# A change to a kernel

A Trainium2 kernel in Tile. Each change is traced through the code before it is run; then its result is given, and at the end why.

## The inputs

From the reference program:

~~~python
D_MODEL = 1024
BATCH = 1
SEQ = 1024
DEPTH = 1
GRID_W = 64
N_HEADS = 8
HEAD_DIM = 64
ATTN_W = N_HEADS * HEAD_DIM
NA_WIN_H = 8
NA_WIN_W = 16
SSM_W = 512
SSM_GROUP = 16
SSM_GROUPS = SSM_W // SSM_GROUP
SSM_STATE = 64
N_DIR = 2
DT_MIN = 1e-3
DT_MAX = 1e-1
LAMBDA_RE_MAX = -1e-4
N_BRANCH = 2
IN_COLS = 3 * ATTN_W + SSM_W + N_BRANCH * D_MODEL
D_FF = 2816
PLE_DIM = 256
RMS_EPS = 1e-6
kernel_name = "hybrid_natten_s5_macaron_block"
~~~

The reference program's inputs, by name, type and shape:

~~~text
x: float32 [1, 1024, 1024]
p: float32 [1, 1, 1024, 256]
ffn1_norm: float32 [1, 1024]
ffn1_w_gate: float32 [1, 1024, 2816]
ffn1_w_up: float32 [1, 1024, 2816]
ffn1_w_down: float32 [1, 2816, 1024]
mix_norm: float32 [1, 1024]
w_in: float32 [1, 1024, 4096]
na_rpb: float32 [1, 8, 15, 31]
ssm_lam_re: float32 [1, 2, 32, 64]
ssm_lam_im: float32 [1, 2, 32, 64]
ssm_log_dt: float32 [1, 2, 32]
ssm_b_re: float32 [1, 2, 32, 64, 16]
ssm_b_im: float32 [1, 2, 32, 64, 16]
ssm_c_re: float32 [1, 2, 32, 16, 64]
ssm_c_im: float32 [1, 2, 32, 16, 64]
ssm_d: float32 [1, 512]
ssm_glu_w: float32 [1, 512, 512]
ssm_glu_b: float32 [1, 512]
w_attn_out: float32 [1, 512, 1024]
w_ssm_out: float32 [1, 512, 1024]
w_out: float32 [1, 1024, 1024]
ffn2_norm: float32 [1, 1024]
ffn2_w_gate: float32 [1, 1024, 2816]
ffn2_w_up: float32 [1, 1024, 2816]
ffn2_w_down: float32 [1, 2816, 1024]
ple_norm: float32 [1, 1024]
ple_w_gate: float32 [1, 1024, 1024]
ple_w_proj: float32 [1, 256, 1024]
final_norm: float32 [1024]
~~~

## The kernel

This version passes the check below. Parts that the changes do not touch are left out, as marked.

~~~python
import math
from contextlib import ExitStack, nullcontext
import concourse.bass as bass
import concourse.tile as tile
from concourse import mybir
from concourse._compat import with_exitstack
F32 = mybir.dt.float32
F32R = mybir.dt.float32r
I32 = mybir.dt.int32
AF = mybir.ActivationFunctionType
ALU = mybir.AluOpType
PSUM = bass.MemoryType.PSUM
DRAM = bass.MemoryType.DRAM
P = 128
SEQ = 1024
HT = 512
NF = 22
NK = 8
NH = 8
GRID = 64
L = 8
NCH = SEQ // L
NPAIR = 16
NPD = 32
XP = 2 * (NCH + 1)
XR = NPAIR * XP
KC0 = (0, 8, 24, 40)
KNC = (24, 32, 32, 24)
# ... lines 29 to 34 left out
PRI = 300
@with_exitstack
def encoder_block(ctx, tc, I, out):
    nc = tc.nc
    V, A, G, T = nc.vector, nc.scalar, nc.gpsimd, nc.tensor
    sb = ctx.enter_context(tc.tile_pool(name="sb", bufs=1))
    ps = ctx.enter_context(tc.tile_pool(name="ps", bufs=8, space=PSUM))
    dr = ctx.enter_context(tc.tile_pool(name="dr", bufs=1, space=DRAM))
# ... lines 43 to 49 left out
    def tl(tag, bufs, shape, dt=F32, name=None):
        return sb.tile(shape, dt, tag=tag, bufs=bufs, name=name or tag)
    NX = 56
    def tx(name, dt=F32R):
        return tl("x", NX, [P, HT], dt, name)
    cur = {"hid": (sb, "x", NX)}
    def at(kind, shape, dt, name):
        pool, tag, bufs = cur[kind]
        return pool.tile(list(shape), dt, tag=tag, bufs=bufs, name=name)
    def tst(name="st"):
        return at("st", [P, 1024], F32, name)
    def tw(name, shape=(P, 1024), dt=F32R):
        return at("w", shape, dt, name)
    def thid(name, shape=(P, HT), dt=F32R):
        return at("hid", shape, dt, name)
    def tmp(name, shape=(P, HT), dt=F32):
        return at("tmp", shape, dt, name)
    def tmq(name, shape=(P, HT)):
        return at("tmp", shape, F32, name)
    def bank(name):
        return ps.tile([P, HT], F32, tag="ps", name=name)
    def dtile(name, shape):
        return dr.tile(list(shape), F32, name=name)
    gains = const("gains", [P, 5, NK])
    nc.scalar.dma_start(gains, I["gains"])
    V.tensor_scalar(gains, gains, -0.5, None, ALU.mult)
    ones = const("ones", [P, P])
    V.memset(ones, 1.0 / SEQ)
    eps = const("eps", [P, 2])
    dummy = eps[:, 1:2]
    eps = eps[:, 0:1]
    V.memset(eps, 1.0e-6)
    A.activation(dummy, eps, AF.Copy)
# ... lines 83 to 99 stand in the diff
    side = {"gen": None, "wait": 0}
    def start(gen):
        side["gen"], side["wait"] = gen, next(gen, None)
        if side["wait"] is None:
            side["gen"] = None
    def tick():
        if side["gen"] is None:
            return
        side["wait"] -= 1
        if side["wait"] <= 0:
            gen, side["gen"] = side["gen"], None
            w = next(gen, None)
            if w is not None:
                side["gen"], side["wait"] = gen, w
    def force():
        side["wait"] = 0
        tick()
    def drain():
        gen, side["gen"] = side["gen"], None
        if gen is not None:
            for _ in gen:
                pass
    def split(hi, lo, src, eng=V):
        A.copy(hi, src)
        return eng.tensor_tensor(lo, src, hi.bitcast(F32), ALU.subtract)
    def ksl(k):
        return slice(k * P, (k + 1) * P)
    def loadw2(src, eng=V):
        st = tst("wst")
        nc.sync.dma_start(st, src)
        hi, lo = tw("wh"), tw("wl")
        split(hi, lo, st, eng)
        return hi, lo
    def loadw(src, eng=V):
        hi, lo = loadw2(src, eng)
        return [(hi[:, ksl(k)], lo[:, ksl(k)]) for k in range(NK)]
    def loadh(src, st_kind="tmp", w_kind="w", eng=V):
        res = []
        for i in range(2):
            st = at(st_kind, [P, HT], F32, "wsh")
            nc.sync.dma_start(st, src[:, i * HT:(i + 1) * HT])
            hi, lo = at(w_kind, [P, HT], F32R, "whh"), at(w_kind, [P, HT], F32R, "whl")
            split(hi, lo, st, eng)
            res += [(hi[:, ksl(k)], lo[:, ksl(k)]) for k in range(4)]
        return res
    def mm3(o, w, x, first, last, more=False):
        (wh, wl), (xh, xl) = w, x
        T.matmul(o, lhsT=wh, rhs=xh, start=first, stop=False, skip_group_check=more)
        T.matmul(o, lhsT=wh, rhs=xl, start=False, stop=False, skip_group_check=more)
        T.matmul(o, lhsT=wl, rhs=xh, start=False, stop=last, skip_group_check=more)
    def hsl(t):
        return slice(t * HT, (t + 1) * HT)
    whole = {}
    def new_h():
        hb = whole["hb"] = tl("h", 1, [P, 2 * XR], F32, "hbuf")
        whole["h"] = hb[:, 0:2 * NK * HT].rearrange("p (j t c) -> p j t c", t=2, c=HT)
        return [[hb[:, (2 * j + t) * HT:(2 * j + t + 1) * HT] for t in range(2)] for j in range(NK)]
# ... lines 157 to 160 left out
        A.activation(r, m, AF.Abs_reciprocal_sqrt, bias=eps)
# ... lines 162 to 164 left out
    class Norm:
        def __init__(self, h, t, acc=None, rs=None):
            self.h, self.t, self.acc, self.rest, self.n = h, t, None, None, HT
# ... lines 168 to 176 left out
        def square(self, j, eng):
# ... lines 178 to 182 left out
            self.more.append(sq)
        def bring(self, j, last):
            if self.acc is None:
                self.acc = bank("ms")[:, 0:self.n]
            sq = tmq("sq", [P, self.n])
            A.activation(sq, self.h[j][self.t], AF.Square)
            T.matmul(self.acc, lhsT=ones, rhs=sq, start=self.rest is None, stop=last)
            self.rest = sq
        def stat(self, r=None, summed=False):
            if summed:
                m = self.acc
            else:
                m = bank("ms")[:, 0:self.n]
                sums = [self.acc] + self.more
                for i, sq in enumerate(sums):
                    T.matmul(m, lhsT=ones, rhs=sq, start=i == 0, stop=i == len(sums) - 1)
# ... lines 199 to 202 left out
        def apply(self, gi, res, every):
            for j in range(NK):
# ... lines 205 to 207 left out
                hi, lo = tx("xh"), tx("xl")
                split(hi, lo, xn)
                res.append((hi, lo))
                yield every
    def halves(h, gi, store=None):
# ... lines 213 to 223 left out
        def second(wait, every):
# ... lines 225 to 228 left out
        return xn, done, first, second
# ... lines 230 to 237 left out
    A7 = ("a12", "a11", "s1", "s2", "s4", "s3", "a22")
    ACC7 = "ZXYXYXX"
    NEW7 = (True, True, True, False, False, False, False)
    class Seven:
        def __init__(self, h, gi, up=None):
            self.h, self.gi, self.plain = h, gi, up is not None
            self.ops = {name: [] for name in ("a21",) + A7}
            self.last = []
            if self.plain:
                self.sq = [thid("sq", dt=F32) for _ in range(NK)]
                self.blk = [[None] * 4 for _ in range(2)]
                for n in (1, 3, 0, 2):
                    for g in range(2):
                        self.blk[g][n] = at("hid", [P, HT], F32, "wblk")
                self.acc, self.rs, self.q = ([up.tile([P, HT], F32, name=n + str(t)) for t in range(2)] for n in ("acc", "rs", "q"))
                self.xg = [[tw("xg", [P, HT], F32) for _ in range(NK)], [tmp("xg") for _ in range(NK)]]
                return
            self.blk = [[at("hid", [P, HT], F32, "wblk") for _ in range(4)] for _ in range(2)]
            self.lo = [tx("wl") for _ in range(4)]
            self.nn = [Norm(h, t, thid("acc", dt=F32), thid("rs", dt=F32)) for t in range(2)]
            self.a21 = [(tx("xh"), tx("xl")) for _ in range(4)]
# ... lines 259 to 264 left out
        def stat(self, t):
            m = bank("ms")
            T.matmul(m, lhsT=ones, rhs=self.acc[t], start=True, stop=True)
# ... lines 268 to 270 left out
        def early(self):
            yield 10
            self.stat(0)
            for j in range(NK):
                self.gain(j, 1)
            yield 2
            for j in range(NK):
                self.scale(j, 0)
            yield 6
            for j in range(NK):
                self.add(j, 1)
            yield 2
            for k in range(4):
                self.put("a12", self.h[4 + k][0])
# ... lines 285 to 287 left out
            for k in range(4):
                self.put("a11", self.h[k][0])
# ... lines 290 to 298 left out
        def put(self, name, src):
            hi, lo = self.a21[len(self.ops[name])] if name == "a21" else (tx("xh"), tx("xl"))
            if self.plain:
                split(hi, lo, src)
                self.ops[name].append((hi, lo))
# ... lines 304 to 316 left out
        def second(self, wait, every):
# ... lines 318 to 326 left out
        A.activation(blk[i], blk[i], AF.Copy, scale=-1.0)
        G.dma_start(blk[i], src, accum_op=ALU.add)
    def b_operand(blk, i, src=None):
        b11, b12, b21, b22 = blk
        if src is None and i in (2, 3, 6):
# ... lines 332 to 334 left out
        hi, lo = tw("wh", [P, HT]), tw("wl", [P, HT])
        mark["ins"] = split(hi, lo, (b21, b11, b11, b11, b22, b12, b11)[i]).ins
        if src is not None and i in (1, 2, 3):
# ... lines 338 to 343 left out
    class Ffn:
# ... lines 345 to 354 left out
        def load_first(self, n, c0=0, c1=HT):
# ... lines 356 to 370 left out
        def sums(self, every):
# ... lines 372 to 383 left out
            def s1(k):
                ss.append(tmp("s12"))
                V.tensor_tensor(ss[k], h[k][1], h[k + 4][1], ALU.add)
            def s3(k):
                V.tensor_tensor(h[k][1], h[k][0], h[k][1], ALU.subtract)
            def s2(k):
# ... lines 390 to 470 left out
        def load(self, item):
            if item[0] == "C":
                return
            if item[0] == "A":
                _, p, i, g = item
# ... lines 476 to 478 left out
            _, i, j = item
# ... lines 480 to 488 left out
        def prep(self, item):
            if item[0] == "C":
                _, c, g = item
# ... lines 492 to 499 left out
            if item[0] == "A":
                _, p, i, g = item
# ... lines 502 to 505 left out
            _, i, j = item
# ... lines 507 to 524 left out
        def run_plain(self, c):
            xg = self.seven.xg[int(c[0]) - 1]
            os_ = [bank(n + c) for n in "gu"]
# ... lines 528 to 540 left out
        def run_a(self, item):
            _, p, i, g = item
# ... lines 543 to 566 left out
        def run(self):
            items = [("C", c, g) for c in C4 for g in range(2)]
# ... lines 569 to 571 left out
            for n, item in enumerate(items):
# ... lines 573 to 596 left out
                _, i, j = item
# ... lines 598 to 636 left out
    def gen_params():
# ... lines 638 to 641 left out
        lr, li, ld = prm[:, 0], prm[:, 1], prm[:, 2]
# ... lines 643 to 669 left out
        s2, c2 = c32("s2"), c32("c2")
        yield 8
        A.activation(s2, y, AF.Sin, scale=0.5)
        A.activation(c2, y, AF.Sin, scale=0.5, bias=hpi)
# ... lines 674 to 676 left out
        V.scalar_tensor_tensor(sn, s2, 2.0, c2, ALU.mult, ALU.mult)
        V.tensor_scalar(cs, cm1, 1.0, None, ALU.add)
        pw = pools["g"].tile([P, (L + 1) * 2 * NPD], F32, tag="em", bufs=1, name="pw").rearrange("p (n r g) -> p n r g", r=2, g=NPD)
# ... lines 680 to 695 left out
        fr, fi = gconst("fr", [P, NPD]), gconst("fi", [P, NPD])
# ... lines 697 to 702 left out
        V.tensor_tensor(fi, fi, t1, ALU.subtract)
        V.tensor_tensor(fi, fi, den, ALU.mult)
        yield 2
        tq = tmp("tq", [P, 4, NPD])
        n = 1
        while n < L:
            a0, a1 = pw[:, 1:n + 1, 0], pw[:, 1:n + 1, 1]
            b0 = pw[:, n:n + 1, 0].broadcast_to([P, n, NPD])
            b1 = pw[:, n:n + 1, 1].broadcast_to([P, n, NPD])
            d0, d1 = pw[:, n + 1:2 * n + 1, 0], pw[:, n + 1:2 * n + 1, 1]
            tt = tq[:, 0:n]
            V.tensor_tensor(d0, a0, b0, ALU.mult)
            V.tensor_tensor(tt, a1, b1, ALU.mult)
            V.tensor_tensor(d0, d0, tt, ALU.subtract)
            V.tensor_tensor(d1, a0, b1, ALU.mult)
            V.tensor_tensor(tt, a1, b0, ALU.mult)
            V.tensor_tensor(d1, d1, tt, ALU.add)
            n *= 2
            yield 2
        pg = gconst("pg", [P, 2, NPD, L])
        pe = gconst("pe", [P, 2, NPD, L + 1])
        w0 = pw[:, 0:1, 0, 0:1]
        for ri in range(2):
            for d in range(2):
                for tab, m, up_ in ((pe, L + 1, d == 0), (pg, L, d == 1)):
                    src = bass.AP(tensor=w0.tensor, offset=w0.offset + ri * NPD + d + (0 if up_ else (m - 1) * 2 * NPD),
                                  ap=[list(w0.ap[0]), [2, NPAIR], [2 * NPD if up_ else -2 * NPD, m]])
                    G.tensor_copy(tab[:, ri, d::2], src)
        rho = const("rho", [P, 2, 2, NPD])
        for r in range(2):
            V.tensor_copy(rho[:, 0, r], pw[:, L, 0])
        V.tensor_copy(rho[:, 1, 0], pw[:, L, 1])
        V.tensor_scalar(rho[:, 1, 1], pw[:, L, 1], -1.0, None, ALU.mult)
        gen.update(fr=fr, fi=fi, pg=pg, pe=pe, rho=rho)
        dk = gconst("dk", [32, NPAIR])
# ... lines 738 to 740 left out
        gen.update(dk=dk, dm=dm)
    bcs = {}
    def load_bc(pr):
        if pr < NPAIR:
            bcs[pr] = pools["g"].tile([P, 6, 2, 16], F32, tag="bc", bufs=1, name="bc")
            nc.sync.dma_start(bcs[pr], I["ssm_bc"][pr])
    def gen_pair(pr):
        pd = slice(2 * pr, 2 * pr + 2)
        bc = bcs.pop(pr)
        bb = pools["g"].tile([P, 3, 2, 16], F32, tag="bb", bufs=1, name="bb")
        t16 = pools["g"].tile([P, 2, 2, 16], F32, tag="t16", bufs=1, name="t16")
# ... lines 752 to 758 left out
        gm = pools["g"].tile([P, 2, 2, L, 16], F32, tag="gm", bufs=1, name="gm")
        em = pools["g"].tile([P, 2, 2, L + 1, 16], F32, tag="em", bufs=1, name="em")
        tv = tmp("tv", [P, 2, 2, L, 16])
        tg = pools["g"].tile([P, 2, 2, L + 1, 16], F32, tag="tg", bufs=1, name="tg")
        def cmul(o, t, k, n, m, c0):
# ... lines 764 to 767 left out
            first, second = c0
            G.tensor_tensor(o, pb(0), ib(first), ALU.mult)
            G.tensor_tensor(t, pb(1), ib(second), ALU.mult)
            G.tensor_tensor(o, o, t, ALU.add)
        cmul(gm, tv, "pg", L, bb, (1, 0))
        cmul(em, tg, "pe", L + 1, bc, (0, 1))
        load_bc(pr + 1)
        for g in range(2):
            ev = em[g * 64:(g + 1) * 64].rearrange("p r d n o -> p r (d n o)")[:, :, 16:16 + 2 * P]
            nc.sync.dma_start(e_d[2 * pr + g].rearrange("(r p) c -> p r c", r=2)[:, :, P:3 * P], ev)
        bd = pools["g"].tile([P, 2, 2, 32], F32, tag="bd", bufs=1, name="bd")
# ... lines 779 to 781 left out
        return lambda: gen_pair_products(pr, gm, em, bd)
    def gen_pair_products(pr, gm, em, bd):
        tp = bank("tp")
        for d in range(2):
            for ri in range(2):
                T.transpose(tp[:, (2 * d + ri) * P:(2 * d + ri + 1) * P],
                            gm[:, ri, d].rearrange("p s i -> p (s i)"), ident)
        fm = tmp("fm")
        for d in range(2):
            A.copy(fm[:, d * 256:(d + 1) * 256].rearrange("p (g r q) -> p g r q", g=2, r=2),
                   tp[:, d * 256:(d + 1) * 256].rearrange("p (r g q) -> p g r q", g=2, r=2))
        nc.scalar.dma_start(f_d[pr], fm)
        kp = bank("kp")
        for d, (o, lag) in enumerate(((128, 0), (0, 1))):
            for ri in range(2):
                T.matmul(kp[0:32, o:o + P], lhsT=bd[:, ri, d],
                         rhs=em[:, ri, d, lag:lag + L].rearrange("p n o -> p (n o)"),
                         start=(ri == 0), stop=(ri == 1))
        ka = pools["g"].tile([32, 240], F32, tag="ka", bufs=1, name="ka")
        A.copy(ka[:, 0:128], kp[0:32, 0:128])
        A.copy(ka[:, 128:240], kp[0:32, 144:256])
        V.tensor_tensor(ka[:, 112:128], ka[:, 112:128], kp[0:32, 128:144], ALU.add)
        V.scalar_tensor_tensor(ka[:, 112:128], gen["dm"], gen["dk"][:, pr:pr + 1], ka[:, 112:128], ALU.mult, ALU.add)
        for g in range(2):
            k0 = ka[g * 16:(g + 1) * 16, (L - 1) * 16:(L - 1) * 16 + 1]
            lags = bass.AP(tensor=k0.tensor, offset=k0.offset, ap=[list(k0.ap[0]), [-16, L], [1, P]])
            nc.sync.dma_start(e_d[2 * pr + g].rearrange("(s i) c -> i s c", s=L)[:, :, 0:P], lags)
    f_cm = tc.tile_pool(name="f1", bufs=1)
    fp = f_cm.__enter__()
    cur.update(tmp=(fp, "m", 18), w=(fp, "w", 12))
    up_cm = tc.tile_pool(name="up", bufs=1)
# ... lines 813 to 816 left out
    def load_x(j, t):
        nc.sync.dma_start(h[j][t], I["xT"][ksl(j), hsl(t)])
    s7 = Seven(h, 0, up)
    def gen_all():
        while "g" not in pools:
# ... lines 822 to 825 left out
        for pr in range(NPAIR):
            fin = gen_pair(pr)
            yield 25 if pr < NPAIR - 2 else 40
            fin()
            yield 4
    def store_h(m, t):
        nc.scalar.dma_start(h_d[:, (2 * m + t) * HT:(2 * m + t + 1) * HT], h[m][t])
    U = {name: [] for name in ("a21",) + A7}
# ... lines 834 to 837 left out
    def u_put(name, src):
        hi, lo = tx("xh"), tx("xl")
        split(hi, lo, src)
        U[name].append((hi, lo))
    def u_norm(j, t):
        with behind_():
            V.scalar_tensor_tensor(h[j][t], h[j][t], gains[:, 1, j:j + 1], un[t].r, ALU.mult, ALU.mult)
        u_put(("a11", "a12", "a21", "a22")[2 * t + j // 4], h[j][t])
    def u_first():
# ... lines 847 to 849 left out
        for j in range(NK):
            u_norm(j, 0)
# ... lines 852 to 856 left out
    for j in range(NK):
# ... lines 858 to 864 left out
    for j in range(NK):
        load_x(j, 1)
    for j in range(NK):
        s7.gain(j, 0)
        s7.add(j, 0)
    pools = {}
    def begun():
        order_cm.__exit__(None, None, None)
        up_cm.__exit__(None, None, None)
        pools["gp"] = tc.tile_pool(name="gp", bufs=1)
        pools["g"] = pools["gp"].__enter__()
    ffn.begun = begun
    start(chain(s7.early(), ffn.sums(1), gen_all()))
    ffn.run()
    drain()
# ... lines 880 to 889 stand in the diff
        o = bank(name)
        for k in range(NK):
            mm3(o, w[k], U[("a11", "a12", "a21", "a22")[2 * t + k // 4]][k % 4], k == 0, k == NK - 1)
# ... lines 893 to 921 stand in the diff
    def new_x():
        xt = tl("h", 1, [P, 2 * XR], F32, "X")
        x0 = xt[:, 0:1]
        X.update(t=x0.tensor, o=x0.offset, p=x0.ap[0], v=xt.rearrange("p (r g n) -> p r g n", r=2, g=NPAIR))
        for r in range(2):
            V.memset(X["v"][:, r, :, 0:1], 0.0)
# ... lines 928 to 934 stand in the diff
        for d in range(2):
            nc.sync.dma_start(fm[d], f_d[pr, :, d * 256:(d + 1) * 256])
        return load_u(pr), fm
    def inject(pr, ut, fm):
        o = bank("inj")
        for g in range(2):
            for d in range(2):
                T.matmul(o[:, (2 * g + d) * NCH:(2 * g + d + 1) * NCH], lhsT=fm[d][:, g * P:(g + 1) * P],
                         rhs=ut[:, g], start=True, stop=True)
        for g in range(2):
            for r in range(2):
                dst = X["v"][g * 64:(g + 1) * 64, r, pr, 1:1 + 2 * NCH]
                src = o[r * 64:(r + 1) * 64, g * 256:(g + 1) * 256]
                if g == r:
                    A.copy(dst, src)
                else:
                    V.tensor_copy(dst, src)
    rho4 = gen["rho"].rearrange("p k r (g d) -> p k (r g) d", d=2)
    sc = const("sc", [P, 2, 2 * NPAIR, 2])
    s0 = sc[:, 0:1, 0:1, 0:1]
    cross = bass.AP(tensor=s0.tensor, offset=s0.offset + 6 * NPAIR,
                    ap=[list(s0.ap[0]), [-2 * NPAIR, 2], [1, 2 * NPAIR]])
    cross1 = sc[:, 0].rearrange("p (r g) d -> p r (g d)", r=2)
    scan = {"c": 0}
    def scan_steps(n):
        for c in range(scan["c"], min(scan["c"] + n, NCH)):
            x0, x1 = (xap(o, [[XP, 2 * NPAIR], [257 - 2 * o, 2]]) for o in (c, c + 1))
            both = xap(c, [[0, 2], [XP, 2 * NPAIR], [257 - 2 * c, 2]])
# ... lines 963 to 966 left out
    def ssm_load(pr):
        ms = []
        for g in range(2):
            em = ta("emi")
            nc.sync.dma_start(em, e_d[2 * pr + g])
            ms.append(em.rearrange("p (a b) -> p a b", a=3))
        return ms, load_u(pr)
    def ssm_out(pr, ms, ut):
        xs = tmp("xs", [P, 2, 2, NCH])
        for g in range(2):
            for r in range(2):
                s0 = X["v"][g * 64:(g + 1) * 64, r, pr, 0:1]
                both = bass.AP(tensor=s0.tensor, offset=s0.offset, ap=[list(s0.ap[0]), [NCH + 2, 2], [1, NCH]])
                (A.copy if g == r else V.tensor_copy)(xs[r * 64:(r + 1) * 64, g], both)
        def go():
            o = bank("yo")
            for g in range(2):
                oo = o[:, g * NCH:(g + 1) * NCH]
                T.matmul(oo, lhsT=ms[g][:, 0], rhs=ut[:, g], start=True, stop=False)
                for d in range(2):
# ... lines 987 to 1018 stand in the diff
            n = 12 * TN[v]
# ... lines 1020 to 1034 stand in the diff
        V.tensor_tensor_reduce(out=sm.rearrange("p (r c) -> p r c", c=n), in0=s3,
                               in1=tab.rearrange("p (r c) -> p r c", c=n), scale=-1.0, scalar=3.0e38,
                               op0=ALU.add, op1=ALU.min, accum_out=st[:, 0:1])
        A.activation(sm, sm, AF.Exp, bias=st[:, 0:1], scale=-1.0, accum_out=st[:, 1:2])
        V.reciprocal(st[:, 2:3], st[:, 1:2])
        A.activation(sm, sm, AF.Copy, scale=st[:, 2:3])
        return sm
    def attn_turn(cb, sm):
        kp = 4 * KNC[cb]
        tp = bank("pt")
        for g in range(3):
            T.transpose(tp[0:kp, ksl(g)], sm[:, g * kp:(g + 1) * kp], ident)
        ph, pl = ta("pth", dt=F32R), ta("ptl", dt=F32R)
        A.copy(ph[0:kp], tp[0:kp, 0:384])
        V.tensor_tensor(pl[0:kp], tp[0:kp, 0:384], ph[0:kp].bitcast(F32), ALU.subtract)
        return ph, pl
    def attn_values(hd, rb, cb, O, ph, pl):
        kp = 4 * KNC[cb]
        hl = vld[hd, cb]
        for g in range(3):
            T.matmul(O[:, ksl(cb)], lhsT=hl[0:kp, rb + g], rhs=ph[0:kp, ksl(g)], start=(g == 0), stop=False,
                     skip_group_check=True)
            T.matmul(O[0:64, ksl(cb)], lhsT=hl[0:kp, rb + g, 0:64], rhs=pl[0:kp, ksl(g)], start=False, stop=(g == 2),
                     skip_group_check=True)
        if cb == 3:
            ot, ol = tmp("ot"), tmp("ol")
            A.copy(ol[0:64], O[64:128])
            V.tensor_tensor(ot[0:64].rearrange("p (r b c) -> p b r c", r=8, b=4),
# ... lines 1063 to 1081 stand in the diff
        return w
    def glu_half(t):
        os_ = [bank("glu") for _ in range(4)]
        for k in range(4):
            w = glu_w(k)
            y = tmp("yh", dt=F32R), tmp("yl", dt=F32R)
            split(*y, ygs[t, k])
            yield 2
            for m in range(4):
                mm3(os_[m], (w[:, 0, ksl(m)], w[:, 1, ksl(m)]), y, k == 0, k == 3)
        for m in range(4):
            sg = tmp("sg")
            A.activation(sg, os_[m], AF.Sigmoid, bias=glub[:, m:m + 1])
            V.tensor_tensor(sg, sg, ygs.pop((t, m)), ALU.mult)
            nc.scalar.dma_start(y2_d[ksl(m), hsl(t)], sg)
        yield 2
    stored, ready = set(), set()
# ... lines 1099 to 1118 stand in the diff
        while 0 not in ready:
            scan_steps(1)
            yield 1
        units = [(hd, rb, cb) for hd in range(NH) for rb in range(2) for cb in range(4)]
        n = len(units)
        load_tab(0, 0)
        load_k(0)
        load_q(0, 0)
        for cb in range(4):
            load_v(0, cb)
        for _ in range(6):
# ... lines 1130 to 1132 left out
        lo, so = {}, {}
        for j in range(n + 5):
            if j < n:
                hd, rb, cb = units[j]
                b = 2 * hd + rb
                load_tab(b + cb // 2, (1, 2, 0, 0)[cb]) if cb < 3 else None
                if cb == 1 and rb == 0:
                    load_q(hd, 1)
                if cb == 1 and rb == 1 and hd + 1 < NH:
                    while hd + 1 not in ready:
                        yield 1
# ... lines 1144 to 1150 stand in the diff
                pts[j - 2] = attn_turn(units[j - 2][2], sms.pop(j - 2))
            if 0 <= j - 4 < n:
                hd, rb, cb = units[j - 4]
                if cb == 0:
                    O[hd, rb] = bank("O")
                attn_values(hd, rb, cb, O[hd, rb], *pts.pop(j - 4))
# ... lines 1157 to 1174 stand in the diff
        glu_load(0)
        yield 5
        glu_act(0)
        glu_load(1)
        yield 2
        glu_act(1)
        for t in range(2):
            yield from glu_half(t)
    start(mixer_side())
# ... lines 1184 to 1194 stand in the diff
        split(hi, lo, st)
# ... lines 1196 to 1231 stand in the diff
            for k in range(0, 4, 2):
                st = tst("br")
                nc.sync.dma_start(st.rearrange("p (k c) -> p k c", k=2),
                                  o_d[k * P:(k + 2) * P, hsl(t)].rearrange("(k p) c -> p k c", p=P))
                for i in range(2):
                    hi, lo = tx("bh"), tx("bl")
                    split(hi, lo, st[:, hsl(i)])
                    res.append((hi, lo))
            return res
        for k in range(4):
            st = tmp("br")
            hi, lo = tx("bh"), tx("bl")
            nc.sync.dma_start(st.rearrange("p (s c) -> p s c", s=L),
                              y2_d[ksl(k)].rearrange("p (s c) -> p s c", s=L)[:, :, t * 64:(t + 1) * 64])
            sv = st.rearrange("p (s c) -> p c s", s=L)
            hv, lv = (x.rearrange("p (c s) -> p c s", s=L) for x in (hi, lo))
            split(hv, lv, sv)
            res.append((hi, lo))
        return res
    def load_was(m):
        st = tst("wst")
        nc.sync.dma_start(st, I["was"][m])
        res = []
        for i in range(2):
            hi, lo = tx("wh"), tx("wl")
            split(hi, lo, st[:, hsl(i)])
            res += [(hi[:, ksl(k)], lo[:, ksl(k)]) for k in range(4)]
# ... lines 1259 to 1264 stand in the diff
            b = (2, 0, 1, 3)[i]
            kind, m = pairs[n]
            w = ((m, 4 + m) if kind == "qk" else (16 + 2 * m, 17 + 2 * m))[b % 2]
            blk = sblk.setdefault(n, [None] * 4)
            blk[b] = tmp("blk")
            nc.sync.dma_start(blk[b], win[w][:, hsl(b // 2)])
    def s_prep(n, i):
        smade[n, i] = b_operand(sblk[n], i)
    def s_out(n, c, t, second, src):
        kind, m = pairs[n]
        if kind == "g":
            if c == "21":
# ... lines 1277 to 1283 stand in the diff
            A.activation(hi, src, AF.Copy, scale=0.125)
            V.scalar_tensor_tensor(lo, src, 0.125, hi.bitcast(F32), ALU.mult, ALU.subtract)
        else:
            def view(x):
                return x.rearrange("p (b r c) -> p r b c", b=4, r=8)
            sv = src.rearrange("p (r b c) -> p r b c", r=8, b=4)
# ... lines 1290 to 1296 stand in the diff
        if i in (0, 2, 3):
            c, a = (("11", "Z"), None, ("22", "Y"), ("12", "X"))[i]
            z[c] = tmp("z" + c)
            A.copy(z[c], o[a])
            return
        c, a = {1: ("11", "X"), 4: ("12", "Y"), 5: ("22", "X"), 6: ("21", "X")}[i]
# ... lines 1303 to 1308 stand in the diff
        if NEW7[i]:
# ... lines 1310 to 1321 stand in the diff
            s_load(*items[done_["l"]])
            done_["l"] += 1
# ... lines 1324 to 1335 stand in the diff
        nc.sync.dma_start(s3, s_d[k])
        s3s.append(s3)
    oy, W0 = [[], []], []
    for n, item in enumerate(items):
        s_ahead(n + 1)
        if n in (1, 2):
            for k in range(2):
                u_put("s3", s3s.pop(0))
        if n == len(items) - 6:
            drain()
            oy[0].append(load_br(0, 0))
        if n == len(items) - 5:
            W0.append(load_was(0))
            W0.append(load_was(1))
        if n == len(items) - 4:
            oy[0].append(load_br(0, 1))
        if n == len(items) - 3:
            oy[1].append(load_br(1, 0))
        if n == len(items) - 2:
            oy[1].append(load_br(1, 1))
        s_run(*item)
    ap_cm.__exit__(None, None, None)
    lp = ctx.enter_context(tc.tile_pool(name="lt", bufs=1, reuse_waits="tile"))
    cur.update(tmp=(lp, "m", 17), w=(lp, "w", 20))
    h = new_h()
    for t in range(2):
        for j in range(NK):
            nc.sync.dma_start(h[j][t], h_d[:, (2 * j + t) * HT:(2 * j + t + 1) * HT])
    def h2_block(j, t):
        return h2_d[:, (2 * j + t) * HT:(2 * j + t + 1) * HT]
    def merged(m, t):
        s7.nn[t].add(m)
        nc.scalar.dma_start(h2_block(m, t), h[m][t])
    def load_h2(j, t):
        nc.sync.dma_start(h[j][t], h2_block(j, t))
# ... lines 1371 to 1373 left out
    def branches(W, todo):
        for i, t, b in todo:
            o = banks[i, t, b] = bank("br")
            for k in range(4):
                mm3(o, W[i][4 * b + k], oy[t][b][k], k == 0, k == 3)
                tick()
    def gates(m, t):
        gts = []
        for b in range(2):
            gt = tmp("gt")
            nc.sync.dma_start(gt, g_d[8 * b + m, :, hsl(t)])
            A.activation(gt, gt, AF.Sigmoid)
            gts.append(gt)
        return gts
    def gated(gts, m, i, t):
        mg[m, t] = thid("mg", dt=F32)
        with tc.high_priority(offset=PRI):
            for b, gt in enumerate(gts):
                V.tensor_tensor(gt, banks.pop((i, t, b)), gt, ALU.mult)
            V.tensor_tensor(mg[m, t], gts[0], gts[1], ALU.add)
    def out_place(n, j):
        return I["wout"][j + (n // 2) * 4][:, (n % 2) * HT:(n % 2 + 1) * HT]
    def out_load(n):
        for j in range(4):
            blk[j][n] = at("hid", [P, HT], F32, "wblk")
            nc.sync.dma_start(blk[j][n], out_place(n, j))
    def out_left(i, j):
        a, b, c, d = (mg.get((m, t)) for t in range(2) for m in (j, 4 + j))
        def s1():
            ss[j] = thid("ss", dt=F32)
            V.tensor_tensor(ss[j], c, d, ALU.add)
        def s2():
            V.tensor_tensor(ss[j], ss[j], a, ALU.subtract)
            V.tensor_tensor(c, a, c, ALU.subtract)
        def s4():
            V.tensor_tensor(b, b, ss[j], ALU.subtract)
        return (b, a, ss.get(j), ss.get(j), b, c, d)[i], {1: s1, 2: s2, 3: s4}.get(i)
    def out_prep(i, j):
        src, then = out_left(i, j)
# ... lines 1413 to 1417 left out
    def out_run(i, j):
        a, (hi, lo) = made.pop((i, j))
        for q in range(4):
            if NEW7[i] and j == 0:
                acc[ACC7[i], q] = bank("d" + ACC7[i].lower())
            mm3(acc[ACC7[i], q], (hi[:, ksl(q)], lo[:, ksl(q)]), a, NEW7[i] and j == 0, j == 3, not NEW7[i])
            tick()
            if j == 3:
                m, t = q + (4 if i in (2, 3, 4, 5) else 0), 1 if i in (2, 5, 6) else 0
                with tc.high_priority(offset=PRI):
# ... lines 1428 to 1431 left out
    blk = [[None] * 4 for _ in range(4)]
    steps = [(i, j) for i in range(7) for j in range(4)]
    LA = 6
    for m0 in range(0, NK, 2):
# ... lines 1436 to 1439 left out
        for t in range(2):
            for i in range(2):
                if t == 1 and 0 < m0 < NK - 2:
                    Wn.append(loadh(I["was"][m0 + 2 + i]))
# ... lines 1444 to 1446 left out
            if m0 == NK - 2 and t == 0:
                for s_ in steps[:LA]:
                    out_prep(*s_)
# ... lines 1450 to 1453 left out
    for n_, (i, j) in enumerate(steps):
# ... lines 1455 to 1472 left out
    def ple_ahead():
        ple_w(0)
        for k in range(2):
            st = tmp("pst")
            nc.sync.dma_start(st, I["pT"][ksl(k), hsl(0)])
            phl[k, 0] = (tx("pph"), tx("ppl"))
            split(*phl[k, 0], st)
        wpp.append(loadh(I["wpp"][0], w_kind="hid"))
        ple_w(1)
    ffn.hooks["B", 6, 2] = ple_ahead
    start(chain(s7.second(10, 1), ffn.sums(2)))
# ... lines 1484 to 1486 left out
    QT = HT // 2
    parts = [(0, 0, HT), (1, 0, QT), (1, QT, HT)]
    class Fin(Norm):
        def __init__(self, part):
            t, c0, c1 = parts[part]
            self.h = [[hj[t][:, c0:c1]] for hj in h]
            self.t, self.acc, self.rest, self.n = 0, None, None, c1 - c0
            self.a0, self.rs, self.more = None, None, []
            self.osl = slice(t * HT + c0, t * HT + c1)
    fin = [Fin(i) for i in range(3)]
    def products(m, part):
        t, c0, c1 = parts[part] if part < 3 else (1, 0, HT)
        n = c1 - c0
        a, b = bank("pg")[:, 0:n], bank("pp")[:, 0:n]
        for k in range(NK):
            mm3(a, W[m][k], [x[:, c0:c1] for x in pn[t][k]], k == 0, k == NK - 1)
            tick()
        for k in range(2):
            mm3(b, wpp[m // 4][(m % 4) * 2 + k], [x[:, c0:c1] for x in phl[k, t]], k == 0, k == 1)
            tick()
        return a, b, tmp("ps", [P, n]), h[m][t][:, c0:c1]
# ... lines 1508 to 1511 left out
        A.activation(hm, hm, AF.Copy, scale=gains[:, 4, m:m + 1])
    def embed(m, part):
        a, b, s, hm = products(m, part)
        with tc.high_priority(offset=PRI):
# ... lines 1516 to 1520 left out
    def finish(part, js=range(0, NK, 2)):
        f = fin[part]
        t, c0, c1 = parts[part]
        hv = whole["h"][:, :, t, c0:c1]
# ... lines 1525 to 1549 left out
    steps = [(m, 0) for m in range(4)] + [(m, 3) for m in range(4)] + [(m, 0) for m in range(4, NK)]
    steps += [(4, 3), (5, 3), (6, 1), (7, 1)]
    ahead = {0: (2,), 1: (3,), 3: (4,), 5: (5,), 6: (6,), 7: (7,)}
    for n, (m, part) in enumerate(steps):
        ple_w(*ahead.get(n, ()))
        if n == 0:
            for k in range(2):
                st = tmp("pst")
                nc.sync.dma_start(st, I["pT"][ksl(k), hsl(1)])
                phl[k, 1] = (tx("pph"), tx("ppl"))
                split(*phl[k, 1], st)
            wpp.append(loadh(I["wpp"][1], w_kind="hid"))
# ... lines 1562 to 1569 left out
def _layout(x, p, ffn1_norm, ffn1_w_gate, ffn1_w_up, ffn1_w_down, mix_norm, w_in, na_rpb,
# ... lines 1571 to 1610 left out
    src = np.concatenate([rpb, np.full((NH, 1), NEG, np.float32)], 1)
    tabs = []
    for rb in range(2):
# ... lines 1614 to 1616 left out
        for cb in (0, 1, 3):
            c, kc = 16 * cb + cc, KC0[cb] + np.arange(KNC[cb])
            c0 = np.clip(c - 8, 0, 48)[:, None]
# ... lines 1620 to 1641 left out
~~~

## The check

Each version is built for the chip and then run in the instruction-level simulator with its race detector on. The run must end, and the outputs must be finite and agree with the reference within bounds. A version can fail by a data race, a semaphore race, a deadlock, NaN or inf, wrong values, a read of memory that it has not written, or a refusal by the build. The simulator fills memory that was never written with NaN and refuses most reads of bytes that still belong to an earlier tile. Tile gives a tile its slot at its first write; tiles of one tag take their slots in the order in which the code first writes them, while other ready work may be reordered; a deadlock over slots is found when the kernel is built.

## Change 1, to the kernel above

~~~diff
--- before.py
+++ after.py
@@ -83,17 +83,17 @@
     ident = const("ident", [P, P])
     glub = const("glub", [P, 4], 64)
     h_d = dtile("h_d", [P, NK * SEQ])
-    u_d = dtile("u_d", [NPD, P, NCH])
+    u_d = dtile("u_d", [4, P, L, NCH])
     a1_d = dtile("a1_d", [NF // 2, 7, P, HT])
     a2_d = dtile("a2_d", [NF // 2, 7, P, HT])
     h2_d = dtile("h2_d", [P, NK * SEQ])
-    v_d = dtile("v_d", [SEQ, 1024])
+    v_d = dtile("v_d", [NH, 4 * GRID, 512])
     q_d = dtile("q_d", [4, 2, P, SEQ])
     k_d = dtile("k_d", [4, 2, P, SEQ])
     s_d = dtile("s_d", [4, P, HT])
     o_d = dtile("o_d", [512, SEQ])
     g_d = dtile("g_d", [16, P, SEQ])
-    y_d = dtile("y_d", [NPD, P, NCH])
+    y_d = dtile("y_d", [4, P, L, NCH])
     y2_d = dtile("y2_d", [512, SEQ])
     f_d = dtile("f_d", [NPAIR, P, 512])
     e_d = dtile("e_d", [NPD, P, 384])
@@ -880,10 +880,10 @@
     pools["gp"].__exit__(None, None, None)
     f_cm.__exit__(None, None, None)
     win = I["win"]
-    NM = 22
+    NM = 24
     ap_cm = tc.tile_pool(name="ap", bufs=1, reuse_waits="tile")
     ap_ = ap_cm.__enter__()
-    cur.update(st=(ap_, "k4", 3), w=(ap_, "m", NM), tmp=(ap_, "m", NM))
+    cur.update(st=(ap_, "k4", 2), w=(ap_, "m", NM), tmp=(ap_, "m", NM))
     def ta(name, shape=(P, 384), dt=F32):
         return ap_.tile(list(shape), dt, tag="a", bufs=12, name=name)
     def proj(w, t, name):
@@ -893,29 +893,28 @@
             tick()
         return o
     def u_second():
-        yield 10
+        yield 6
         un[1].stat()
         yield 1
+        for j in (0, 1, 2, 3, 4, 5, 6, 7):
+            u_norm(j, 1)
+            yield 1
+        yield 3
         for k in range(4):
-            u_norm(k, 1)
-            yield 1
-            u_norm(4 + k, 1)
             G.tensor_tensor(h[4 + k][1], h[k][1], h[4 + k][1], ALU.add)
             s3 = tmp("s3")
             G.tensor_tensor(s3, h[k][0], h[k][1], ALU.subtract)
-            nc.scalar.dma_start(s_d[k], s3)
-            yield 1
+            nc.gpsimd.dma_start(s_d[k], s3)
+            yield 3
+            u_put("s1", h[4 + k][1])
         for k in range(4):
-            u_put("s1", h[4 + k][1])
             G.tensor_tensor(h[4 + k][1], h[4 + k][1], h[k][0], ALU.subtract)
-            yield 1
+            yield 2
+            u_put("s2", h[4 + k][1])
         for k in range(4):
-            u_put("s2", h[4 + k][1])
             G.tensor_tensor(h[4 + k][0], h[4 + k][0], h[4 + k][1], ALU.subtract)
-            yield 1
-        for k in range(4):
+            yield 2
             u_put("s4", h[4 + k][0])
-            yield 1
     X = {}
     def xap(off, dims):
         return bass.AP(tensor=X["t"], offset=X["o"] + off, ap=[list(X["p"])] + [list(d) for d in dims])
@@ -928,7 +927,9 @@
             V.memset(X["v"][:, r, :, XP - 1:XP], 0.0)
     def load_u(pr):
         ut = ta("ut", [P, 2, NCH])
-        nc.sync.dma_start(ut, u_d[2 * pr:2 * pr + 2].rearrange("g p c -> p g c"))
+        for g in range(2):
+            i0 = (2 * pr + g) % 8 * 16
+            nc.sync.dma_start(ut[:, g], u_d[pr // 4, i0:i0 + 16].rearrange("i s c -> s i c"))
         return ut
     def inject_load(pr):
         fm = [ta("fmi", [P, 256]) for _ in range(2)]
@@ -987,32 +988,29 @@
                     T.matmul(oo, lhsT=ms[g][:, 1 + d], rhs=xs[:, g, d], start=False, stop=(d == 1))
             ys = tmp("ys", [P, 2, NCH])
             A.copy(ys, o[:, 0:2 * NCH].rearrange("p (g c) -> p g c", g=2))
-            nc.scalar.dma_start(y_d[2 * pr:2 * pr + 2].rearrange("g p c -> p g c"), ys)
+            for g in range(2):
+                o0 = (2 * pr + g) % 8 * 16
+                nc.scalar.dma_start(y_d[pr // 4, o0:o0 + 16].rearrange("o t c -> t o c"), ys[:, g])
         return go
-    vdr = v_d.rearrange("(r c) d -> r c d", c=GRID)
-    khs, qs, vld, tabs = {}, {}, {}, {}
-    kl_ = {}
+    vdr = v_d.rearrange("h (r c) d -> h r c d", r=4)
+    vds = v_d.rearrange("h p (g a d) -> p g a h d", g=4, a=2)
+    khl, qs, vld, tabs = {}, {}, {}, {}
+    halves2 = slice(0, 64), slice(64, P)
     def load_k(hd):
         hp, i = hd // 2, hd % 2
-        ds = slice(i * 64, (i + 1) * 64)
-        if not kl_:
-            kl_["t"] = ap_.tile([P, SEQ], F32R, tag="k4", bufs=3, name="kl")
-        kh = khs[hd] = ap_.tile([P, SEQ], F32R, tag="k4", bufs=3, name="kh")
-        for s_ in (slice(0, 64), slice(64, P)):
-            nc.sync.dma_start(kh[s_].bitcast(F32), k_d[hp, 0, ds])
-        nc.sync.dma_start(kl_["t"][ds].bitcast(F32), k_d[hp, 1, ds])
+        t = khl[hd] = ap_.tile([P, SEQ], F32R, tag="k4", bufs=2, name="khl")
+        for a, s_ in enumerate(halves2):
+            nc.sync.dma_start(t[s_].bitcast(F32), k_d[hp, a, halves2[i]])
     def load_q(hd, rb):
         hp, i = hd // 2, hd % 2
-        ds, other = slice(i * 64, (i + 1) * 64), slice((1 - i) * 64, (2 - i) * 64)
-        q = qs[hd, rb] = tmp("qs", dt=F32R)
-        nc.sync.dma_start(q[ds].bitcast(F32), q_d[hp, 0, ds, hsl(rb)])
-        nc.sync.dma_start(q[other].bitcast(F32), q_d[hp, 1, ds, hsl(rb)])
+        qs[hd, rb] = [tmp("q" + n, dt=F32R) for n in "hl"]
+        for a in range(2):
+            for s_ in halves2:
+                nc.sync.dma_start(qs[hd, rb][a][s_].bitcast(F32), q_d[hp, a, halves2[i], hsl(rb)])
     def load_v(hd, cb):
         n = 4 * KNC[cb]
         hl = tmp("vhl", [P, 4, 2 * 64], F32R)
-        for g in range(4):
-            nc.sync.dma_start(hl[0:n, g].bitcast(F32),
-                              vdr[4 * g:4 * g + 4, KC0[cb]:KC0[cb] + KNC[cb], hd * 128:(hd + 1) * 128])
+        nc.sync.dma_start(hl[0:n].rearrange("p g d -> p (g d)").bitcast(F32), vdr[hd, :, KC0[cb]:KC0[cb] + KNC[cb]])
         vld[hd, cb] = hl
     def load_tab(b, v):
         if b < 2 * NH:
@@ -1020,15 +1018,12 @@
             tabs[b, v] = ta("tb")[:, 0:n]
             nc.sync.dma_start(tabs[b, v], I["tabs"][b, :, TOFF[v]:TOFF[v] + n])
     def attn_scores(hd, rb, cb):
-        ds = slice((hd % 2) * 64, (hd % 2 + 1) * 64)
         n = KNC[cb]
         nk = 12 * n
-        q = qs[hd, rb][:, ksl(cb)]
-        def kv(kt):
-            return kt.rearrange("p (r c) -> p r c", c=GRID)[:, 4 * rb:4 * rb + 12, KC0[cb]:KC0[cb] + n]
+        kv = khl[hd].rearrange("p (r c) -> p r c", c=GRID)[:, 4 * rb:4 * rb + 12, KC0[cb]:KC0[cb] + n]
         s3 = bank("s")[:, 0:nk].rearrange("p (r c) -> p r c", c=n)
-        T.matmul(s3, lhsT=q, rhs=kv(khs[hd]), start=True, stop=False)
-        T.matmul(s3, lhsT=q[ds], rhs=kv(kl_["t"])[ds], start=False, stop=True)
+        for a in range(2):
+            T.matmul(s3, lhsT=qs[hd, rb][a][:, ksl(cb)], rhs=kv, start=a == 0, stop=a == 1)
         sm = ta("sm")[:, 0:nk]
         tab = tabs[2 * hd + rb, KVAR[cb]]
         st = ap_.tile([P, 4], F32, tag="stat", bufs=4, name="stat")
@@ -1063,19 +1058,16 @@
                             O[0:64].rearrange("p (b r c) -> p b r c", b=4, r=8),
                             ol[0:64].rearrange("p (b r c) -> p b r c", b=4, r=8), ALU.add)
             nc.scalar.dma_start(o_d[hd * 64:(hd + 1) * 64, hsl(rb)], ot[0:64])
-    ydr = y_d.rearrange("g (t o) c -> g o t c", o=16)
     ygs = {}
     def glu_load(t):
         for m in range(4):
             yt = ygs[t, m] = tmp("yt")
-            yv = yt.rearrange("p (t c) -> p t c", t=4)
-            for g in range(8):
-                nc.sync.dma_start(yv[g * 16:(g + 1) * 16], ydr[8 * m + g][:, 4 * t:4 * t + 4])
+            nc.sync.dma_start(yt, y_d[m, :, 4 * t:4 * t + 4].rearrange("p t c -> p (t c)"))
     def glu_act(t):
         for m in range(4):
             A.activation(ygs[t, m], ygs[t, m], AF.Gelu_apprx_tanh)
     def glu_w(k):
-        w = ap_.tile([P, 2, HT], F32R, tag="k4", bufs=3, name="wgl")
+        w = ap_.tile([P, 2, HT], F32R, tag="k4", bufs=2, name="wgl")
         raw = tmp("wgs")
         nc.sync.dma_start(raw, I["wglu"][k])
         split(w[:, 0], w[:, 1], raw)
@@ -1099,20 +1091,16 @@
     SO = 56
     def mixer_side():
         yield from u_second()
-        while 1 not in stored:
+        while 3 not in stored:
             yield 1
-        yield 4
+        yield 8
         new_x()
         ld = {}
+        for pr in range(2):
+            ld[pr] = inject_load(pr)
+        yield 6
         for pr in range(NPAIR):
-            if pr in (0, 8):
-                while 2 * (pr // 8) + 1 not in stored:
-                    yield 1
-                yield 4
-                ld[pr] = inject_load(pr)
-                ld[pr + 1] = inject_load(pr + 1)
-                yield 6
-            if pr % 8 < 6:
+            if pr + 2 < NPAIR:
                 ld[pr + 2] = inject_load(pr + 2)
             inject(pr, *ld.pop(pr))
             yield 3
@@ -1144,7 +1132,7 @@
                     load_q(hd + 1, 0)
                 if rb == 0 and cb == 2 and hd + 1 in ready:
                     load_k(hd + 1)
-                if rb == 1 and cb == 2 and hd + 1 < NH and hd + 1 not in khs:
+                if rb == 1 and cb == 2 and hd + 1 < NH and hd + 1 not in khl:
                     load_k(hd + 1)
                 sms[j] = attn_scores(hd, rb, cb)
             if 0 <= j - 2 < n:
@@ -1157,18 +1145,16 @@
                 if rb == 1 and hd + 1 < NH:
                     load_v(hd + 1, cb)
             scan_steps(2)
-            yield 4
+            if j >= n:
+                lo[j - n] = ssm_load(j - n) if j - n < 3 else None
+            yield 4 if j % 4 == 3 else 3
         scan_steps(NCH)
-        DL = 3
-        for p in range(NPAIR + DL):
-            if p == 0:
-                for q in range(2):
-                    lo[q] = ssm_load(q)
-            if p + 2 < NPAIR:
+        for p in range(NPAIR + 1):
+            if 3 <= p + 2 < NPAIR:
                 lo[p + 2] = ssm_load(p + 2)
             if p < NPAIR:
                 so[p] = ssm_out(p, *lo.pop(p))
-            if 0 <= p - 1 < NPAIR:
+            if p > 0:
                 so.pop(p - 1)()
             yield 2
         yield 3
@@ -1184,11 +1170,14 @@
     W = [loadh(win[12 + m], "hid", "hid") for m in range(2)]
     W += [loadh(win[14 + m], "tmp", "w") for m in range(2)]
     Wv = []
-    def load_wv(k):
+    def load_wv():
+        k = len(Wv)
+        if k == NK:
+            return
         st = tmp("wvs")
         nc.sync.dma_start(st, I["wv"][k // 2][:, hsl(k % 2)])
-        if k < 3:
-            w = ap_.tile([P, 2, HT], F32R, tag="k4", bufs=3, name="wv4")
+        if k < 2:
+            w = ap_.tile([P, 2, HT], F32R, tag="k4", bufs=2, name="wv4")
             hi, lo = w[:, 0], w[:, 1]
         else:
             hi, lo = tw("wvh", [P, HT]), tw("wvl", [P, HT])
@@ -1196,36 +1185,39 @@
         Wv.append((hi, lo))
     for t in range(2):
         for m in range(4):
-            if t == 0 or m > 1:
-                load_wv(len(Wv))
+            if t == 1:
+                load_wv()
             o = proj(W[m], t, "sin")
             su = tmp("su")
             with tc.high_priority(offset=PRI):
                 A.copy(su.rearrange("p (s c) -> p c s", s=L), o.rearrange("p (c s) -> p c s", s=L))
-            for g in range(8):
-                nc.sync.dma_start(u_d[8 * m + g].rearrange("(s i) c -> i s c", s=L)[:, :, t * 64:(t + 1) * 64],
-                                  su[g * 16:(g + 1) * 16].rearrange("i (s c) -> i s c", s=L))
+            nc.sync.dma_start(u_d[m, :, :, t * 64:(t + 1) * 64],
+                              su.rearrange("i (s c) -> i s c", s=L))
             if t == 1:
                 stored.add(m)
-    while len(Wv) < NK:
-        load_wv(len(Wv))
-    def value(tt):
-        o = bank("v")
-        t, c0 = tt // 4, (tt % 4) * P
+    def values(t):
+        os_ = [bank("v") for _ in range(4)]
         for k in range(NK):
+            load_wv()
+            if t == 1 and k == 2:
+                s_ahead(-2)
+            if t == 1 and k == 5:
+                s_ahead(0)
             wh, wl = Wv[k]
-            xh, xl = (x[:, c0:c0 + P] for x in U[("a11", "a12", "a21", "a22")[2 * t + k // 4]][k % 4])
-            T.matmul(o, lhsT=xh, rhs=wh, start=(k == 0), stop=False)
-            T.matmul(o, lhsT=xh, rhs=wl, start=False, stop=False)
-            T.matmul(o, lhsT=xl, rhs=wh, start=False, stop=(k == NK - 1))
-            tick()
-        vh, vl = tmp("vh", dt=F32R), tmp("vl", dt=F32R)
-        with tc.high_priority(offset=PRI):
-            A.copy(vh, o)
-            V.tensor_tensor(vl, o, vh.bitcast(F32), ALU.subtract)
-        dst = v_d[tt * P:(tt + 1) * P, :].rearrange("p (h a d) -> p h a d", h=NH, a=2)
-        for i, x in enumerate((vh, vl)):
-            nc.scalar.dma_start(dst[:, :, i], x.rearrange("p (h d) -> p h d", h=NH).bitcast(F32))
+            xs = U[("a11", "a12", "a21", "a22")[2 * t + k // 4]][k % 4]
+            for i in range(4):
+                xh, xl = (x[:, ksl(i)] for x in xs)
+                T.matmul(os_[i], lhsT=xh, rhs=wh, start=(k == 0), stop=False)
+                T.matmul(os_[i], lhsT=xh, rhs=wl, start=False, stop=False)
+                T.matmul(os_[i], lhsT=xl, rhs=wh, start=False, stop=(k == NK - 1))
+                tick()
+        for i in range(4):
+            vh, vl = tmp("vh", dt=F32R), tmp("vl", dt=F32R)
+            with tc.high_priority(offset=PRI):
+                A.copy(vh, os_[i])
+                V.tensor_tensor(vl, os_[i], vh.bitcast(F32), ALU.subtract)
+            for j, x in enumerate((vh, vl)):
+                nc.scalar.dma_start(vds[ksl(i % 2), 2 * t + i // 2, j], x.rearrange("p (h d) -> p h d", h=NH).bitcast(F32))
     def load_br(t, b):
         res = []
         if b == 0:
@@ -1259,6 +1251,9 @@
         return res
     pairs = [("qk", 0), ("qk", 1), ("g", 0), ("qk", 2), ("g", 1), ("qk", 3)] + [("g", m) for m in range(2, 8)]
     items = [(n, i) for n in range(len(pairs)) for i in range(7)]
+    for n in range(7, len(items), 7):
+        items[n - 1:n + 1] = items[n], items[n - 1]
+    later = []
     sblk, smade, sacc, sz = {}, {}, {}, {}
     def s_load(n, i):
         if i < 4:
@@ -1277,7 +1272,7 @@
                 z, src = tmp("z21"), src
                 A.copy(z, src)
                 src = z
-            (nc.scalar if c == "21" else nc.sync).dma_start(g_d[2 * m + second, :, hsl(t)], src)
+            later.append((nc.sync, g_d[2 * m + second, :, hsl(t)], src))
             return
         hi, lo = tmp("qkh", dt=F32R), tmp("qkl", dt=F32R)
         if second:
@@ -1290,7 +1285,7 @@
             A.copy(view(hi), sv)
             V.tensor_tensor(view(lo), sv, view(hi).bitcast(F32), ALU.subtract)
         for i, x in enumerate((hi, lo)):
-            nc.scalar.dma_start((k_d if second else q_d)[m, i, :, hsl(t)], x.bitcast(F32))
+            later.append((nc.scalar, (k_d if second else q_d)[m, i, :, hsl(t)], x.bitcast(F32)))
     def s_evac(n, i):
         o = sacc
         z = sz.setdefault(n, {})
@@ -1303,6 +1298,10 @@
         if c != "21":
             V.tensor_tensor(z[c], o[a], z[c], ALU.add)
         s_out(n, c, int(c[0]) - 1, int(c[1]) - 1, o[a] if c == "21" else z.pop(c))
+    def s_store():
+        while later:
+            q, dst, src = later.pop(0)
+            q.dma_start(dst, src)
     def s_run(n, i):
         hi, lo = smade.pop((n, i))
         a = ACC7[i]
@@ -1310,12 +1309,15 @@
             sacc[a] = bank("p" + a.lower())
         for k in range(4):
             mm3(sacc[a], (hi[:, ksl(k)], lo[:, ksl(k)]), U[A7[i]][k], NEW7[i] and k == 0, k == 3, not NEW7[i])
+            if k == 2:
+                s_store()
+                if i == 1 and n > 0 and pairs[n - 1][0] == "qk":
+                    m = pairs[n - 1][1]
+                    ready.update((2 * m, 2 * m + 1))
             tick()
         with tc.high_priority(offset=PRI):
             s_evac(n, i)
-        if i == 6 and pairs[n][0] == "qk":
-            ready.update((2 * pairs[n][1], 2 * pairs[n][1] + 1))
-    LL, LP = 5, 2
+    LL, LP = 4, 2
     done_ = {"l": 0, "p": 0}
     def s_ahead(n):
         while done_["l"] < min(len(items), n + LL):
@@ -1324,12 +1326,8 @@
         while done_["p"] < min(len(items), n + LP):
             s_prep(*items[done_["p"]])
             done_["p"] += 1
-    for tt in range(NK):
-        if tt == 4:
-            s_ahead(-2)
-        if tt == 6:
-            s_ahead(0)
-        value(tt)
+    for t in range(2):
+        values(t)
     s3s = []
     for k in range(4):
         s3 = tmp("s3")
~~~

### Trace

**Step 1. Hunks in order.**
- DRAM: `u_d`, `y_d` become `[4, P, L, NCH]`, and `v_d` becomes `[NH, 256, 512]`.
- Tags: `"m"` 22 to 24 slots, `"k4"` 3 to 2.
- `u_second`: new order and yields, and `s_d` is stored from GpSimd.
- `load_u`, `ssm_out`: one DMA per group.
- Attention: `khl` stacks hi/lo, `qs` is a pair of tiles, `load_v` is one DMA, scores take two full matmuls.
- `glu_load`: one DMA per tile. `glu_w`: `k4` with 2.
- `mixer_side`: waits for 3 in `stored`; two injection loads are primed; ssm loads come early.
- `load_wv`, `values(t)`: four banks at once.
- `items`: neighbours swapped at each pair boundary. New `later` list and `s_store`; `ready` moves; `LL` is 4.

**Step 2. Does `u_d` keep its meaning?** The writer stores `su` viewed as `i (s c)` into `u_d[m, :, :, t*64:(t+1)*64]`, shapes [128, 8, 64]. For pr=0, g=1 the reader takes `i0`=16, `u_d[0, 16:32]` as `s i c`, giving partition s*16+i. For pr=5, g=0: 10%8*16=32 and m=1, which is group 10. For pr=15, g=1: 31%8*16=112, m=3. All 32 groups map correctly. `while 3 not in stored` puts every store ahead of the first load, so that mapping closes.

**Step 3. `y_d`.** Writer partition t*16+o goes to `y_d[pr//4, o0+o, t]`. The reader `y_d[m, :, 4*t:4*t+4]` merges four contiguous 128-runs into 512 columns. Channel m*128+o0+o matches the old `ydr[8*m+g]` row g*16+o.

**Step 4. `v_d`.** Token tile tt=4t+i holds image rows 2tt and 2tt+1. Row group g=tt//2=2t+i//2, and the in-group offset is (i%2)*128. The writer uses `vds[ksl(i % 2), 2 * t + i // 2, j]`. First: t=0,i=0 gives g0, rows 0:128. Middle: t=0,i=3 gives g1, rows 128:256. Last: t=1,i=3 gives g3, 128:256. The reader takes four rows by KNC columns, 512 elements each in order g,a,d, exactly `[P, 4, 128]`. Values agree.

**Step 5. Is the score sum complete?** `khl` holds kh in partitions 0:64 and kl in 64:128. `qs[...][0]` is qh twice, `[1]` is ql twice. The two matmuls give qh·kh+qh·kl+ql·kh+ql·kl. Only the tiny ql·kl term is new. Both halves of each operand are loaded before use, start is on a=0 and stop on a=1, in one bank.

**Step 6. `k4` with two slots.** `wv4` takes two, dead after `values(1)`. Then khl0 and khl1 follow; khl2 is loaded during head 1, when khl0 is finished. `wgl` and the `tst` tiles of `load_br` follow `drain()`. Two slots suffice.

**Step 7. Is any Wv or U operand used before it exists?** Four `load_wv` calls come at t=1, and `values(0)` adds four at k=0..3, each before `Wv[k]`. `u_second` puts a21/a22 by about tick 15 (6+1+8), while the t=0 projections give 32 ticks. Its whole run is about 46 ticks; s1 is needed after well over 100.

**Step 8. Tag `a`, twelve slots, early ssm loads.** At j=64: sms 63 and pts 61, 62 make 5, less 2 after the pop, then plus 3. At j=66: pts 63 (2) plus 9 makes 11. It fits. `lo[3]=None` and `lo[4]=None` are overwritten at p=1 and p=2 before `lo.pop(3)`. Banks: `values` takes 4, injection 1; items hold 3 accumulators beside the attention banks. Nothing needs more than 8 held.

**Step 9. Tag `m`.** During attention, about 4 vhl, 4 q, 6 operands, 4 to 5 blocks, 2 to 3 z and 2 deferred tiles are live, close to 24. Part of `b_operand` is left out, so the exact block lifetimes are not formed. No cycle is shown.

**Step 10. The swap.** The loop runs n=7,14,..,77, giving ..., (0,5), (1,0), (0,6), (1,1). Item (1,0) opens a new Z bank; (0,6) still adds to pair 0's X; (1,1) then opens a new X. `sz` and `sblk` are keyed by pair, so nothing is mixed. Loads of (1,0) precede its prep.

**Step 11. Are deferred q/k stores issued before `ready`?** For pair 0, (0,6) evacuates and appends. (1,1) at k=2 calls `s_store()`, then `ready.update`. The ticks inside that loop follow, so `load_k`'s read is recorded after the store. The last qk pair is index 5, and (6,1) releases it. Those readers are covered.

**Step 12. Is every deferred gate store issued?** The only call of `s_store()` is in `s_run`, at `if k == 2`, before `s_evac(n, i)`. What an item appends is therefore stored by the following item. The last swap is at n=77, so index 83 stays (11,6), with `pairs[11]` = ("g", 7). In `s_run(11,6)`, k=2 flushes what item (11,5) appended. Then `s_evac` takes c="21" and calls `s_out(11, "21", 1, 0, o["X"])`, which copies into `z21` and runs `later.append((nc.sync, g_d[2 * m + second, :, hsl(t)], src))`, that is `g_d[14, :, 512:1024]`. After the loop comes `ap_cm.__exit__(None, None, None)` with no flush. `s_store` is new, so unchanged left-out lines cannot call it. The old code issued this DMA at once.

**Step 13. Who reads that block?** `gates(m, t)` loads `g_d[8 * b + m, :, hsl(t)]`. With b=1, m=6, t=1 that is `g_d[14, :, 512:1024]`. No other writer exists: each (m, second, t) is stored exactly once. The tensor has been written elsewhere, so the tile has its place; these bytes hold the NaN fill. If the load passes it on, `A.activation(gt, gt, AF.Sigmoid)` receives NaN. ScalarE gives NaN for NaN through per-function special results (the Trainium skill, "ScalarE: Activation LUTs", states it measured for exp). The product with `banks` and the sum into `mg[6, 1]` would carry it into the out projection.

**Step 14. Weighing.** The lost last store is certain on every schedule. Slot pressure in `m` is only a possibility and would show earlier, in the build. The layouts, the reordered accumulators and the ready gate hold. The expected first failure is NaN, reached when the second-half gate for m=6 goes through the sigmoid. A report of the same read as unwritten memory is the nearest alternative.

Verdict before the run: it produces NaN or inf (chance of passing: 4 in 100).

### Result

The version produced NaN or inf.

~~~text
NonfiniteError: g_d_85 has 65536 nan elements, 100%
~~~

## Trying a fix

Steps 12 and 13 found it: `g_d_85` is `g_d`, and 65536 elements is one `[128, 512]` block, matching the unstored `g_d[14, :, 512:1024]` that `gates(6, 1)` loads. The last item's deferred store needs a flush after the item loop, before the `ap` pool closes.

~~~diff
--- before.py
+++ after.py
@@ -1353,4 +1353,5 @@
             oy[1].append(load_br(1, 1))
         s_run(*item)
+    s_store()
     ap_cm.__exit__(None, None, None)
     lp = ctx.enter_context(tc.tile_pool(name="lt", bufs=1, reuse_waits="tile"))
~~~

Item (11, 6) leaves exactly one entry in `later`, and `s_store()` now issues it while its `z21` tile's pool is open, so all 32 gate blocks are stored before `gates` runs. No tile or bank is added. The unread remainder of the out projection could still hide a second fault, but the build already succeeded and the earlier mixer loads raised nothing, so a pass is likely. Chance of passing: 91 in 100.

The patched version passed the check.

The run confirms that one flush after the item loop is enough for the check; the patched version was not run on a chip. The patch cures the fault: it issues the missing store, and the waits it adds include those that this store brings: its own for the copy into `z21`, its reader's, and that of whatever next takes the tile's bytes. It gives up nothing, since every other store is still deferred to the next item. The forecast's 32 gate blocks and single leftover entry recount correctly. No other place needs mending: `later` is the only deferred list that change 1 adds.

## Why change 1 failed

The rule comes from the code: a store held in a list exists only if a later call flushes it. `s_run` flushes at `if k == 2`, before its own `s_evac`, so the last item has nothing after it to do so. Before the change, `s_out` issued each DMA at once, which protected the last block.

A chip would be harmed too: the failing program has no write of that block, so the gate would use whatever HBM held there (not run).

The trace in hindsight. Step 12 decided it, and step 13 named the reader; both recount correctly.

Step 6 is false in "`wgl` and the `tst` tiles of `load_br` follow `drain()`": `wgl` is made in `glu_half`, inside `mixer_side`, so it comes by the end of `drain()`; only the `load_br` tiles follow.

Step 8 is false in "less 2 after the pop": at j=64 the 5 already excludes `pts` 60, so adding 3 gives 8. Its 11 at j=66 is right.

Step 14 is off in "reached when the second-half gate for m=6 goes through the sigmoid": the message names `g_d` itself, so the check likely fired at the load before it.

Step 9 rested on left-out lines. The run got past the build, so a slot deadlock in `m` is settled as absent. The trace named no second fault, and the patched version showed none.

To carry over. When a change turns immediate stores into a list flushed at the start or middle of the next iteration, trace the last iteration and check that a flush follows its append before any reader of those bytes and before the source pool closes.
